# A change to a kernel

A Trainium2 kernel in Tile. Each change is traced through the code before it is run; then its result is given, and at the end why.

## The inputs

From the reference program:

~~~python
D_MODEL = 1024
BATCH = 1
SEQ = 1024
DEPTH = 1
RET_HEADS = 4
RET_DK = 256
RET_DV = 512
RET_CHUNK = 128
RET_QK_W = RET_HEADS * RET_DK
RET_V_W = RET_HEADS * RET_DV
ATT_GROUPS = ((128, 1), (512, 4), (2048, 16))
N_ATT_GROUPS = len(ATT_GROUPS)
ATT_HEADS_PER_GROUP = 4
ATT_HEAD_DIM = 128
ATT_GROUP_W = ATT_HEADS_PER_GROUP * ATT_HEAD_DIM
N_ATT_HEADS = N_ATT_GROUPS * ATT_HEADS_PER_GROUP
REL_BUCKETS = 32
REL_MAX_DIST = 2048
D_FF = 4 * D_MODEL
N_BRANCHES = 2
RMS_EPS = 1e-6
GN_EPS = 1e-5
ROPE_BASE = 10000.0
IN_SIZES = ([RET_QK_W, RET_QK_W, RET_V_W, RET_V_W]
            + [ATT_GROUP_W] * (3 * N_ATT_GROUPS)
            + [D_MODEL] * N_BRANCHES)
IN_COLS = sum(IN_SIZES)
IN_OFFSETS = [sum(IN_SIZES[:i + 1]) for i in range(len(IN_SIZES) - 1)]
kernel_name = "hybrid_retention_dilated_attn_block"
_drawn_inputs = setup_inputs
def setup_inputs(seed: int = 0) -> dict:
    key = jax.random.key(seed)
    ks = jax.random.split(key, 18)
    nrm = jax.random.normal
    f32 = jnp.float32
    return {
        "x": nrm(ks[0], (BATCH, SEQ, D_MODEL), f32),
        "c": nrm(ks[1], (BATCH, D_MODEL), f32),
        "w_ada": nrm(ks[2], (DEPTH, D_MODEL, 6 * D_MODEL), f32) * D_MODEL ** -0.5,
        "b_ada": nrm(ks[3], (DEPTH, 6 * D_MODEL), f32) * 0.02,
        "norm1_g": 1.0 + 0.02 * nrm(ks[4], (DEPTH, D_MODEL), f32),
        "w_in": nrm(ks[5], (DEPTH, D_MODEL, IN_COLS), f32) * D_MODEL ** -0.5,
        "rel_bias": nrm(ks[6], (REL_BUCKETS, N_ATT_HEADS), f32) * 0.5,
        "ret_gn_g": 1.0 + 0.02 * nrm(ks[7], (DEPTH, RET_V_W), f32),
        "ret_gn_b": 0.02 * nrm(ks[8], (DEPTH, RET_V_W), f32),
        "w_ret_out": nrm(ks[9], (DEPTH, RET_V_W, D_MODEL), f32) * RET_V_W ** -0.5,
        "w_att_out": nrm(ks[10], (DEPTH, ATT_GROUP_W, D_MODEL), f32) * ATT_GROUP_W ** -0.5,
        "w_o": nrm(ks[11], (DEPTH, D_MODEL, D_MODEL), f32) * D_MODEL ** -0.5,
        "norm2_g": 1.0 + 0.02 * nrm(ks[12], (DEPTH, D_MODEL), f32),
        "w_ff1": nrm(ks[13], (DEPTH, D_MODEL, D_FF), f32) * D_MODEL ** -0.5,
        "w_ff2": nrm(ks[14], (DEPTH, D_FF, D_MODEL), f32) * D_FF ** -0.5,
        "norm_f_g": 1.0 + 0.02 * nrm(ks[15], (D_MODEL,), f32),
    }
def setup_inputs(seed=0):
    import zlib
    import numpy as np
    out = dict(_drawn_inputs(seed))
    spreads = {}
    factors = {'norm1_g': 5.291,
     'ret_gn_g': 21.418,
     'ret_gn_b': 21.525,
     'norm2_g': 13.749,
     'norm_f_g': 21.063,
     'rel_bias': 14.762}
    for name, (base, spread) in spreads.items():
        noise = np.random.default_rng([zlib.crc32(name.encode()), seed]).standard_normal(out[name].shape)
        drawn = base * np.exp(spread * noise) if base else spread * noise
        out[name] = __import__('jax').numpy.asarray(drawn.astype(out[name].dtype))
    for name, factor in factors.items():
        out[name] = (out[name] * factor).astype(out[name].dtype)
    return out
~~~

## The kernel

This version passes the check below. Parts that the changes do not touch are left out, as marked.

~~~python
import itertools
import math
from contextlib import ExitStack
import numpy as np
import concourse.bass as bass
import concourse.tile as tile
from concourse import mybir
from concourse._compat import with_exitstack
F32 = mybir.dt.float32
F32R = mybir.dt.float32r
AF = mybir.ActivationFunctionType
ALU = mybir.AluOpType
AX = mybir.AxisListType
P = 128
D = 1024
S = 1024
NK = D // P
H = 4
C = 128
NC = S // C
# ... lines 21 to 33 left out
CS_ONE = 140
CS_MH = 141
CS_W = 149
# ... lines 37 to 42 left out
VC_W = 104
class Steps:
# ... lines 45 to 49 left out
        self.marks.append(sum(len(loads) for loads, _, _ in self.steps))
    def add(self, body, loads=(), manual=False):
        self.steps.append((list(loads), body, manual))
    def run(self, pre):
# ... lines 54 to 57 left out
        def issue(hold=None):
            state["hold"] = hold or state["hold"]
            while state["issued"] < min(state["hold"], state["used"] + self.depth):
                i = state["issued"]
                raw = self.pool.tile([P, 1024], F32, tag="raw", name=f"raw{i}")
                src = flat[i][0]
                nc.sync.dma_start(raw if len(src.shape) == 2 else raw.rearrange("p (a b) -> p a b", a=src.shape[1]), src)
                raws[i] = raw
                state["issued"] += 1
# ... lines 67 to 106 left out
def block_kernel(ctx, tc, io, stop=None, dbg=None):
    nc = tc.nc
    ctx.enter_context(tc.manual_schedule())
    def fv(t):
        return t.bitcast(F32)
    dram = ctx.enter_context(tc.tile_pool(name="dram", bufs=1, space=bass.MemoryType.DRAM))
    cst = ctx.enter_context(tc.tile_pool(name="cst", bufs=1))
    wraw = ctx.enter_context(tc.tile_pool(name="wraw", bufs=3))
    whl = ctx.enter_context(tc.tile_pool(name="whl", bufs=3))
# ... lines 116 to 127 left out
    def ps_s(name, shape=(P, 512)):
        return PS["p"].tile(list(shape), F32, tag="s", bufs=PS["n"], name=name)
    vec = cst.tile([P, VC_W], F32, name="vec")
    ct = cst.tile([P, CS_W], F32, name="ct")
    mods = cst.tile([P, 48], F32, name="mods")
    a1 = cst.tile([P, NK], F32, name="a1")
    a2 = cst.tile([P, NK], F32, name="a2")
    dsh = cst.tile([P, NK // 2], F32, name="dsh")
    pad = cst.tile([P, 2 * NK], F32, name="ng2")
    ng2 = pad[:, :NK]
    gnt = cst.tile([P, 64], F32, name="gnt")
    gnv = gnt[:, :32], gnt[:, 32:]
    ident = ct[:, CS_ID:CS_ID + P]
    ones = ct[:, CS_ONE:CS_ONE + 1]
    mhalf = ct[:, CS_MH:CS_MH + 8]
    SH1, SC1, G1, SH2, SC2, G2 = (8 * i for i in range(6))
    steps = Steps(nc, wraw, 3)
    def split_w(raw):
        hi = whl.tile([P, 1024], F32R, tag="wh", name=raw.name + "h")
        lo = whl.tile([P, 1024], F32R, tag="wl", name=raw.name + "l")
        nc.scalar.copy(hi, raw)
# ... lines 149 to 151 left out
    def mm3(outs, w, xs, first, last, skip=False):
        wh, wl = w
        for o, (xh, xl) in zip(outs, xs):
            nc.tensor.matmul(o, wl, xh, start=first, stop=False, skip_group_check=skip)
        for o, (xh, xl) in zip(outs, xs):
            nc.tensor.matmul(o, wh, xl, start=False, stop=False, skip_group_check=skip)
        for o, (xh, xl) in zip(outs, xs):
            nc.tensor.matmul(o, wh, xh, start=False, stop=last, skip_group_check=skip)
# ... lines 160 to 164 left out
    class Blocks:
# ... lines 166 to 170 left out
        def prep(self, *items):
            for q, n in items:
# ... lines 173 to 184 left out
                kind = self.slots.pop(0)
                t = self.place(kind, f"{self.name}w{q}{n}")
                nc.scalar.copy(t[:, :512], src)
# ... lines 188 to 195 left out
        def mm(self, q, n, ms=range(4)):
# ... lines 197 to 200 left out
            if ps[bank] is None:
                ps[bank] = ps_s(f"{self.name}p{q}{bank}")
# ... lines 203 to 206 left out
            if ms[-1] == 3 and self.kept(kind):
                self.slots.append(kind)
        def post(self, q, n):
            a, d, b, c = self.ps[q]
            if n == "11":
                self.t[q] = self.temps(f"{self.name}t{q}")
                nc.scalar.copy(self.t[q][0], a)
                return
            u, v = self.t[q]
            if n == "s1":
                nc.scalar.copy(v, d)
                self.held.add(q)
            elif n == "s2" and q in self.held:
# ... lines 220 to 222 left out
            elif n == "s2":
# ... lines 224 to 226 left out
            elif n == "12":
                self.out(q, "11", a)
            elif n == "22":
                self.out(q, "21", c, u)
            elif n == "s4":
                self.out(q, "12", u, d)
        def run(self, items, sums, before=lambda q, n: None, after=lambda q, n: None, ahead=()):
            items_ahead = lambda i: i + 1 < len(items) and items[i + 1][1] in ahead
            for i, (q, n) in enumerate(items):
                before(q, n)
                self.mm(q, n)
                if n in ahead:
                    self.post(q, n)
                while sums and len(self.slots) > 1:
                    self.prep(sums.pop(0))
                if not items_ahead(i):
                    self.flush()
                if n not in ahead and n != "s1":
# ... lines 245 to 248 left out
    cb = right0.tile([P, 1024], F32, name="cb")
    hpool_ctx = ExitStack()
    hpool = hpool_ctx.enter_context(tc.tile_pool(name="hpool", bufs=1))
    hh = [hpool.tile([P, S], F32R, name=f"hh{k}") for k in range(NK)]
    hl = [hpool.tile([P, S], F32R, name=f"hl{k}") for k in range(NK)]
    def halves(h, l):
        return [(h[:, :512], l[:, :512]), (h[:, 512:], l[:, 512:])]
    hx = [halves(hh[k], hl[k]) for k in range(NK)]
    decay = right0.tile([P, H * C], F32, name="decay")
    cs = right0.tile([P, 2, S], F32, name="cossin")
    x_ctx = ExitStack()
    xpool = x_ctx.enter_context(tc.tile_pool(name="xpool", bufs=1, reuse_waits="tile"))
    def x4(name, dt=F32):
        return xpool.tile([P, 1024], dt, tag="x", bufs=26, name=name)
    xt = [x4(f"xt{k}") for k in range(NK)]
    rb1 = x4("rb1")
    onehot = [x4("onehot0"), x4("onehot1")]
    rows = [x4("rows"), onehot[1][:, 384:]]
# ... lines 267 to 277 stand in the diff
        for b in range(nb):
            nc.tensor.matmul(ss[:, b:b + 1], acc[:, b * P:(b + 1) * P], ones, start=True, stop=True)
        if meanwhile:
            meanwhile()
        return rstd_of(ss[:, :nb], name, pool)
    def rstd_of(ss, name, pool):
        nb = ss.shape[1]
        rs = pool.tile([P, 8], F32, tag="rs", bufs=2, name=name + "rs")
        nc.vector.tensor_scalar(rs[:, :nb], ss, 1.0 / D, RMS_EPS, op0=ALU.mult, op1=ALU.add)
        nc.gpsimd.tensor_tensor(rs[:, :nb], rs[:, :nb], mhalf[:, :nb], op=ALU.pow)
        return rs
    def rstd_bcast(rs, b0, nb, name):
        rb = ps_s(name + "rb")
        for b in range(nb):
            nc.tensor.matmul(rb[:, b * P:(b + 1) * P], rs[:, b0 + b:b0 + b + 1].to_broadcast([P, P]),
                             ident, start=True, stop=True)
        return rb[:, :nb * P]
# ... lines 295 to 301 stand in the diff
    def startup(issue, prepare, limits):
        limits = iter(limits)
        first["release"] = lambda: issue(next(limits))
        crow, orow = x4("crow")[:1], x4("orow")[:1, :P]
# ... lines 306 to 350 stand in the diff
            nc.sync.dma_start(bias_d[g][a], src.to_broadcast([P, 384]))
    def mod1(k, parts=(SC1, SH1)):
        for i in parts:
            i += k
            t = early[i]
            nc.vector.scalar_tensor_tensor(t, t, 1.0, cb, op0=ALU.mult, op1=ALU.mult, accum_out=mods[:, i:i + 1])
    def mod_prep(i):
        def prep(raw):
            nc.vector.scalar_tensor_tensor(raw, raw, 1.0, cb, op0=ALU.mult, op1=ALU.mult,
                                           accum_out=mods[:, i:i + 1])
            nc.vector.tensor_add(mods[:, i:i + 1], mods[:, i:i + 1], vec[:, VC_BADA + i:VC_BADA + i + 1])
# ... lines 362 to 380 stand in the diff
        for i in ks:
            mm3(outs, wk(w, order[i]), hx[order[i]], i == 0, i == NK - 1)
    def proj_gen(ps, w):
        for k in range(NK):
            proj_mm(ps, w, [k])
            yield
    def at(gen, n, call):
        for i, _ in enumerate(gen):
            if i == n:
                call()
            yield
    def drain(gen):
        for _ in gen:
            pass
    def weave(main, n, fill, m, lag=0, rest=True):
        done = 0
        for i, _ in enumerate(main):
# ... lines 398 to 413 left out
    R_SMALL = {"sm": ([P, C], F32, 1), "kh": ([P, 2, P], F32R, 1), "kl": ([P, 2, P], F32R, 1), "smh": ([P, C], F32R, 2),
               "sml": ([P, C], F32R, 2)}
    def r_small(n, name):
        if n in R:
            return R.pop(n)
        shape, dt, bufs = R_SMALL[n]
        return R["p"].tile(shape, dt, tag=n, bufs=bufs, name=n + name)
    def j_tile(i):
        return R["p"].tile([P, 2, 4, C], F32R, tag="j", bufs=3, name=f"j{i}")
# ... lines 423 to 433 left out
    def copy_block():
        if copies:
            d, src, n, j = copies.pop(0)
            nc.sync.dma_start(d[n][j], io[src][WB[n], j])
            if n == "s3":
                quarter_sums(d, io[src], j)
# ... lines 440 to 453 left out
    def gn_signs():
        for i, v in enumerate((VC_GNG, VC_GNB)):
            nc.vector.tensor_copy(gnv[i][:, :16], vec[:, v:v + 16])
            nc.vector.tensor_scalar_mul(gnv[i][:, 16:], vec[:, v:v + 16], -1.0)
# ... lines 458 to 464 left out
    NG = H * NC
    qk_d = [dram.tile([P, 4, S], F32, name=f"qkd{h}") for h in range(H)]
    v_d = [dram.tile([P, NC, 2, DV], F32, name=f"vd{h}") for h in range(H)]
    def fetch_qk(i):
        h, c = divmod(i, NC)
        if i > 1:
            hd["qk", i] = R["p"].tile([P, 4, C], F32, tag="qk", bufs=4, name=f"qk{h}{c}")
            nc.sync.dma_start(hd["qk", i], qk_d[h][:, :, c * C:(c + 1) * C])
        elif i == 0:
            t = whl.tile([P, 1024], F32, tag="wl", name="qk01").rearrange("p (a b c) -> p a b c", a=2, b=4)
            for j in range(2):
                hd["qk", j] = t[:, j]
                nc.sync.dma_start(t[:, j], qk_d[0][:, :, j * C:(j + 1) * C])
    def fetch_v(i):
        h, c = divmod(i, NC)
# ... lines 480 to 488 left out
    def jit_qk(i):
        src = hd["qk", i]
        if i > 1:
            t = R.pop("j") if "j" in R else j_tile(i)
# ... lines 493 to 495 left out
        nc.scalar.copy(t[:, 0], src)
        nc.gpsimd.tensor_sub(t[:, 1], src, fv(t[:, 0]))
        hd["j", i] = t
    def s_kt(i):
        p = R["p"]
        g = i
        h, c = divmod(g, NC)
        t = hd["j", g]
        ps = ps_s(f"sT{h}{c}")
        for i in range(2):
            nc.tensor.matmul(ps[:, :2 * C], t[:, 0, 2 + i, :], t[:, :, i, :], start=i == 0, stop=False,
                             skip_group_check=True)
            nc.tensor.matmul(ps[:, :C], t[:, 1, 2 + i, :], t[:, 0, i, :], start=False, stop=i == 1,
                             skip_group_check=True)
        pk = ps_s(f"kT{h}{c}", (P, 2, P)) if c < NC - 1 else None
        if pk is not None:
# ... lines 512 to 514 left out
    def s_halves(g):
        h, c = divmod(g, NC)
        ps, pk = hd.pop(("sk", g))
        if pk is not None:
            kd = ct[:, CS_KDEC + h:CS_KDEC + h + 1]
# ... lines 520 to 524 left out
        nc.scalar.copy(sm, ps[:, :C])
        nc.vector.tensor_add(sm, sm, ps[:, C:2 * C])
        nc.vector.tensor_mul(sm, sm, decay[:, h * C:(h + 1) * C])
        hd["s", g] = (smh, sml)
        def rest():
            nc.scalar.copy(smh, sm)
            return lambda: nc.vector.tensor_sub(sml, sm, fv(smh))
        return rest
    def on_T(h, c):
        po = ps_s(f"oT{h}{c}", (P, 4, P))
        on = hd["o", h, c]
        if c == 0:
            hd["on", h] = [etile(f"on{h}{e}") for e in range(4)]
        for e in range(4):
            nc.tensor.transpose(po[:, e, :], on[:, e * P:(e + 1) * P], ident)
        for e in range(4):
            nc.scalar.copy(hd["on", h][e][:, c * C:(c + 1) * C], po[:, e, :])
# ... lines 542 to 556 left out
    def norm_bias(g):
        h, c = divmod(g, NC)
# ... lines 559 to 562 left out
    def normed(g):
        h, c = divmod(g, NC)
        po, _, gr = hd["o", h, c]
        nb = hd.pop("nb")
        on = R["p"].tile([P, DV], F32, tag="on", bufs=2, name=f"onm{h}{c}")
        nc.scalar.activation(on, po, AF.Identity, scale=gr, bias=nb)
        hd["o", h, c] = on
    def silu(h, e):
        hd["srg", h, e] = etile(f"srg{h}{e}")
        nc.scalar.activation(hd["srg", h, e], flat(hd["rgp"]), AF.Silu)
    def chunk(h, c, ahead, w=None):
        p = R["p"]
        g = NC * h + c
# ... lines 576 to 579 left out
        if g == 2:
            first["release"]()
# ... lines 582 to 586 left out
        if c % 4 == 0:
            if g > 0:
                silu(*divmod(g // 4 - 1, 2))
            hd["rgw"] = hd.pop("w")
            hd["rgp"] = ps_mm(f"rg{h}{c}")
        ks = ((0, 1, 2, 3), (4, 5), (6,), (7,))[c] if g < 4 else range(2 * (c % 4), 2 * (c % 4) + 2)
        early = int(c % 4 > 0)
# ... lines 594 to 601 left out
        elif g + 2 < NG:
# ... lines 603 to 607 left out
        if c < NC - 1:
# ... lines 609 to 612 left out
        gates(ks[:early])
        if c == 0:
            nc.vector.tensor_copy(flat(st), flat(kv))
        elif c < NC - 1:
            nc.vector.scalar_tensor_tensor(flat(st), flat(st), float(GAMMA[h] ** C), flat(kv),
# ... lines 618 to 624 left out
        po = ps_s(f"o{h}{c}")
# ... lines 626 to 630 left out
        if c < NC - 1:
            nc.scalar.copy(flat(sh), flat(kv if c == 0 else st))
# ... lines 633 to 636 left out
        if c % 4 == 0:
            gates(ks[early if g else 2:])
        if g > 1:
            on_T(*divmod(g - 2, NC))
        if c % 4:
            gates(ks[early:])
# ... lines 643 to 647 left out
        nc.vector.tensor_add(gr, ba[:, 1:2], ct[:, CS_EPS + h:CS_EPS + h + 1])
        nc.gpsimd.tensor_tensor(gr, gr, mhalf[:, 0:1], op=ALU.pow)
        hd["o", h, c] = po, ba, gr
        if low:
            low()
        if c < NC - 1:
            nc.vector.tensor_sub(flat(sl), flat(st), fv(flat(sh)))
        ahead(2)
        if gated:
            u_gated(h - 1, c - 2)
        if g == 0:
            jit_qk(g + 2)
        if g == NG - 1:
            norm_bias(g)
            normed(g)
            silu(h, 1)
    def wsplit(ap):
        return ap, split_w
    va_d = [dram.tile([S, 512], F32, name=f"vad{g}") for g in range(3)]
    aq_d = {(p, g, a): dram.tile([P, S], F32, name=f"aqd{p}{g}{a}") for p in range(2) for g in range(3) for a in range(2)}
    h12_d = [dram.tile([P, 2, 512], F32, name=f"h12d{m}") for m in range(4)]
    av = {}
# ... lines 670 to 686 stand in the diff
                t = x4(f"avo{g}{c}")
# ... lines 688 to 711 stand in the diff
                        if k + 2 < NK:
                            mod1(k + 2)
                    elif k + 2 < NK:
                        mod1(k + 2, (SC1,))
                        h1_low(k + 1)
                        mod1(k + 2, (SH1,))
                    else:
# ... lines 719 to 725 stand in the diff
                    for g in range(3):
                        nc.sync.dma_start(brow_d[g], bias_cut(rows, g)[:12])
                    avb_load(0)
                    avb_load(1)
                    for j in range(2):
                        avb_fetch(4, j)
                if k == 5:
                    for j in range(2):
                        avb_sum(j, "s1")
                    avb_load(2)
                    avb_load(3)
                if k == NK - 1:
                    for m in range(4):
                        nc.sync.dma_start(h12_d[m][:, 0], fv(hh[2 * m][:, 512:]))
                        nc.sync.dma_start(h12_d[m][:, 1], fv(hl[2 * m][:, 512:]))
                    sh = mods[:, SH1:SH1 + NK].rearrange("p (m j) -> p m j", j=2)
                    nc.vector.tensor_sub(dsh1, sh[:, :, 0], sh[:, :, 1])
        return body
    XA = {}
    for m in range(4):
        XA["11", m] = hh[2 * m][:, :512], hl[2 * m][:, :512]
        XA["21", m] = hh[2 * m + 1][:, :512], hl[2 * m + 1][:, :512]
        XA["22", m] = hh[2 * m + 1][:, 512:], hl[2 * m + 1][:, 512:]
        XA["t4", m] = hh[2 * m][:, 512:], hl[2 * m][:, 512:]
    def sums_of_h(name):
        low = None
        for m in range(4):
            k = 2 * m + 1
            e, o = xt[2 * m], xt[k]
            e0, e1, o0, o1 = e[:, :512], e[:, 512:], o[:, :512], o[:, 512:]
            sh = mods[:, SH1 + k:SH1 + k + 1]
# ... lines 757 to 759 left out
            elif name == "t3":
                r = e1
                nc.vector.scalar_tensor_tensor(r, e1, dsh1[:, m:m + 1], o1, op0=ALU.add, op1=ALU.subtract)
            elif name == "t2":
# ... lines 764 to 768 left out
            if name != "t4":
                t = x4(f"xa{name}{m}", F32R)
# ... lines 771 to 774 left out
            nc.scalar.copy(hi, r)
# ... lines 776 to 778 left out
    ABW = io["w_av"]
    def avb_tile(n, part, name):
        if n in (2, 4, 6) or n > 11:
            return x4(name, F32R)
        return whl.tile([P, 1024], F32R, tag="w" + part, name=name)
    def avb_load(m):
        AB["w", m] = x4(f"abr{m}")
# ... lines 786 to 799 left out
    def avb_fetch(i, j):
        n = ABSEQ[i]
        raw = AB["w", i, j] = cs[:, j] if n == "s3" else x4(f"abr{n}{j}")
# ... lines 803 to 805 left out
    def avb_split(m, j=None):
        n = m if j is None else 2 * m + j
        sign = 1.0 if j is None else float(VPLAN[ABSEQ[m]][1])
        if j is not None and ABSEQ[m] in ("s1", "s2", "s4"):
            raw = AB["s", j]
        else:
            raw = AB.pop(("w", m) if j is None else ("w", m, j))
        hi, lo = avb_tile(n, "h", f"abh{n}"), avb_tile(n, "l", f"abl{n}")
        nc.scalar.activation(hi, raw, AF.Copy, scale=sign)
# ... lines 815 to 819 left out
        if j is not None and ABSEQ[m] in ("s1", "s2"):
            avb_sum(j, {"s1": "s2", "s2": "s4"}[ABSEQ[m]])
    def avb_mm(i, m):
# ... lines 823 to 830 left out
        for p in range(4):
            if m == 0 and i > 0:
                avb_post(i - 1, p)
            if new and m == 0:
                AB["ps", bank, p] = ps_s(f"av{bank}{p}")
            xh, xl = (z[:, p * P:p * P + P] for z in XA[x, m])
            mm3([AB["ps", bank, p]], (xh, xl), [(wh, wl)], new and m == 0, m == 3, True)
    def avb_post(i, p):
        n = ABSEQ[i]
        ps = AB["ps", VPLAN[n][2], p]
        if n == "11":
            AB["r", p] = x4(f"abr{p}")
        r1, r2 = (AB["r", p][:, 512 * j:512 * j + 512] for j in range(2))
        if n in ("11", "s2"):
            nc.scalar.copy(r1, ps)
# ... lines 846 to 851 left out
        elif n == "s3":
            nc.vector.tensor_sub(r2, r2, ps)
        elif n == "22":
# ... lines 855 to 859 left out
        nc.sync.dma_start(va_d[int(blk[0])][c * C:(c + 1) * C], r1 if n == "s4" else r2)
    def av_blocks(ahead):
        def tables():
            nc.sync.dma_start(cs, io["cossin"])
            nc.sync.dma_start(decay, io["decay"])
# ... lines 865 to 897 left out
        src = io[{"g": "w_gate2", "a": "w_aq", "s": "w_rg2"}.get(pair[0]) or f"w_r{pair[1]}"]
# ... lines 899 to 902 left out
            r = wraw.tile([P, 1024], F32, tag="raw", name=f"wa{q}{part}")
        nc.sync.dma_start(r, src[2 * i + part - 1])
        BA.raw[q, part] = r
    def a_place(kind, name):
        return x4(name, F32R) if kind == "x" else whl.tile([P, 1024], F32R, tag=kind, name=name)
# ... lines 908 to 942 left out
    def rotate(q):
        _, t, h = PAIRS[q]
        u, v = BA.t[q]
        for hf in range(2):
            hs = slice(512 * hf, 512 * hf + 512)
# ... lines 948 to 958 left out
    def queries_keys(ahead):
# ... lines 960 to 970 left out
        def after(q, n):
# ... lines 972 to 984 left out
            if n == ORDER[-1] and PAIRS[q][0] == "r":
                while turns:
                    drain(turns.pop())
# ... lines 988 to 994 left out
        while turns:
            drain(turns.pop())
# ... lines 997 to 1010 left out
        lo, hi, sign = V["w", i, j], v_place(i, "h", j), float(VPLAN[VSEQ[i][1]][1])
        nc.scalar.activation(hi, fv(lo), AF.Copy, scale=sign)
# ... lines 1013 to 1015 left out
        lo, hi, sign = V.pop(("low", i, j))
# ... lines 1017 to 1032 left out
        ps = V["ps", VPLAN[n][2], p]
# ... lines 1034 to 1046 left out
            t = wraw.tile([P, 2, DV], F32R, tag="raw", name=f"vo{i}{p}")
# ... lines 1048 to 1125 left out
    A = {}
# ... lines 1127 to 1195 left out
        hi, lo = ring(f"kh{pair}{g}{a}"), ring(f"kl{pair}{g}{a}")
        src, h_, l_ = by_blocks(ps, g), shaped(hi, g), shaped(lo, g)
# ... lines 1198 to 1200 left out
    def scores_gen(pair, g, a):
# ... lines 1202 to 1205 left out
        for bank in SB[g]:
            ps = ps_s(f"sc{pair}{g}{a}{bank[0]}")
            col = 0
# ... lines 1209 to 1330 left out
    PT = {
# ... lines 1332 to 1339 left out
        for i, (q, half, k) in enumerate(bank):
# ... lines 1341 to 1347 left out
    def pv_mm(g, a, bank, pt, acc, seen):
        ph, pl = pt
        runs = []
        for i, (q, half, k) in enumerate(bank):
# ... lines 1352 to 1355 left out
        for i, q, k, n in runs:
# ... lines 1357 to 1360 left out
            first = bk not in seen
# ... lines 1362 to 1402 left out
    def weave_pv(main, n, pair, *groups):
        parts, waits = sum(4 * len(PT[g]) for g in groups), 2 * len(groups) + 1
        heavy = max(1.0, (parts - waits) / max(1, n - waits))
        total = parts + waits * (heavy - 1)
        done = share = 0
        for wait in pv(pair, *groups):
# ... lines 1409 to 1489 left out
        ps = ps_mm("gate9")
# ... lines 1491 to 1515 left out
    def k4_mm(ps, w, f, xs, ks=range(4)):
# ... lines 1517 to 1549 left out
        src = y_d[:, YB.index(b)] if b in YB else yt_d[b]
# ... lines 1551 to 1588 left out
        lo, hi = Q["w", i, s], r_place(i, "h", s)
# ... lines 1590 to 1598 left out
        hi, lo = Q["w", i, p // 2]
# ... lines 1600 to 1603 left out
        ps = Q["ps", RPLAN[n][2], p]
# ... lines 1605 to 1625 left out
    def r_final(blk, p):
        i, hf = 2 * p + int(blk[0]) - 1, int(blk[1]) - 1
        hs = slice(512 * hf, 512 * hf + 512)
        m, ga = G[1, i][:, hs], Q["ga", blk, p // 2][:, p % 2]
        if blk == "21":
            nc.vector.scalar_tensor_tensor(ga, Q["ps", "a", p], -1.0, ga, op0=ALU.mult, op1=ALU.mult)
# ... lines 1632 to 1691 left out
    def x1_load(f, src=None):
# ... lines 1693 to 1695 left out
    def norm_acc(x, f, key, pool):
# ... lines 1697 to 1701 left out
        else:
            sq = pool.tile([P, 512], F32, tag="nsq", bufs=2, name=f"sq{key}{f}")[:, :n]
            nc.scalar.activation(sq, x, AF.Square)
            (nc.vector if f == 7 else nc.gpsimd).tensor_add(G["acc", key], G["acc", key], sq)
    def wo_step(hf, f):
        def body(w):
# ... lines 1708 to 1716 left out
            hs = slice(512 * hf, 512 * hf + 512)
# ... lines 1718 to 1743 left out
            nc.vector.scalar_tensor_tensor(t, t, a2[:, k:k + 1], G["rb"], op0=ALU.mult, op1=ALU.mult)
# ... lines 1745 to 1765 left out
            t = wraw.tile([P, 1024], F32, tag="raw", name=f"w1r{q}{part}")
# ... lines 1767 to 1769 left out
        BF.raw[q, part] = t
# ... lines 1771 to 1814 left out
    def x_split(name, m, src, pool, tag, bufs, k=None):
# ... lines 1816 to 1825 left out
        nc.scalar.activation(hi, src, AF.Identity, bias=sh)
# ... lines 1827 to 1832 left out
            nc.vector.scalar_tensor_tensor(t, t, a2[:, k:k + 1], G["rb"], op0=ALU.mult, op1=ALU.mult)
# ... lines 1834 to 1904 left out
        for part in (1, 2):
# ... lines 1906 to 1967 left out
        lo = B["x", i, j]
        hi = G["p"].tile([P, S], F32R, tag="g1", bufs=8, name=f"b{i}{j}h")
# ... lines 1970 to 1988 left out
        hi, lo = mh(f"w2h{i}{p}"), mh(f"w2l{i}{p}")
        b_split(hi, lo, src)
        B["w", i, p] = hi, lo
    def b_mm(i, p):
        c, n = SEQ[i]
        bank = PLAN[n][1]
        if n in ("11", "s1", "12"):
            B["ps", bank, p] = ps_s(f"f2{bank}{i}{p}")
        ps, (wh, wl) = B["ps", bank, p], B["w", i, p]
# ... lines 1998 to 2000 left out
    def b_post(i, p):
# ... lines 2002 to 2004 left out
        g = mods[:, G2 + f:G2 + f + 1] if sign > 0 else ng2[:, f:f + 1]
        nc.vector.scalar_tensor_tensor(x, B["ps", bank, p], g, x, op0=ALU.mult, op1=ALU.add)
    def second_ahead(n):
        if n == "11":
            nc.vector.tensor_scalar_mul(ng2, mods[:, G2:G2 + NK], -1.0)
            b_load(0)
            b_raw(0, "21", 0)
        elif n == "s1":
# ... lines 2013 to 2016 left out
        elif n == "s3":
# ... lines 2018 to 2020 left out
        elif n == "12":
            for p in range(4):
                b_w(1, p)
        elif n == "22":
            b_load(1)
    def ff2_blocks(ahead):
        for i, (c, n) in enumerate(SEQ):
# ... lines 2028 to 2037 left out
            if i == len(SEQ) - 2:
                first["release"]()
            for p in range(4):
# ... lines 2041 to 2045 left out
                if B["post"]:
                    b_post(*B["post"].pop())
                B["post"].append((i, p))
                if i == len(SEQ) - 1 and p == 1:
                    b_flush()
                    ahead(1)
        b_flush()
        b_post(*B["post"].pop())
    def a_prep(t):
        def prep(raw):
            hi, lo = b_tiles(f"a{t}")
            nc.scalar.copy(hi, raw)
# ... lines 2058 to 2060 left out
    def ff2(c, j):
        def body(w):
            xs = [halves(*M["a", 4 * c + k]) for k in range(4)]
            for f in range(2):
                i = 2 * j + f
                ps = [ps_s(f"f2{c}{i}{hf}") for hf in range(2)]
                k4_mm(ps, w, f, xs)
                for hf in range(2):
                    x = G["x1", i][:, 512 * hf:512 * hf + 512]
                    nc.vector.scalar_tensor_tensor(x, ps[hf], mods[:, G2 + i:G2 + i + 1], x, op0=ALU.mult, op1=ALU.add)
# ... lines 2071 to 2073 left out
    def last_prep(j):
        def prep(raw):
            for f in range(2):
                src = raw[:, 512 * f:512 * f + 512]
                hi, lo = mh(f"wlh{j}{f}"), mh(f"wll{j}{f}")
                nc.scalar.copy(hi, src)
# ... lines 2080 to 2082 left out
    def ff2_last(r, j):
        t0, n = RUNS[r]
        hs = slice(t0, t0 + n)
        def body():
            for i in (2 * j, 2 * j + 1):
                ps = ps_s(f"f2l{r}{i}")[:, :n]
                for k in range(4):
                    hi, lo = M["a", nff - 4 + k]
                    mm3([ps], wk(WL[i], k), [(hi[:, hs], lo[:, hs])], k == 0, k == 3)
                x = G["x1", i][:, hs]
                nc.vector.scalar_tensor_tensor(x, ps, mods[:, G2 + i:G2 + i + 1], x, op0=ALU.mult, op1=ALU.add)
# ... lines 2094 to 2111 left out
    def fin_rows(r):
        G["rs", r] = rstd_rows(G["acc", f"nf{r}"], f"nf{r}", G["mp"])
    def fin_bcast(r):
        G["rb", r] = rstd_bcast(G["rs", r], 0, RUNS[r][1] // P, f"nf{r}")
    def fin_out(r, tiles):
        t0, n = RUNS[r]
        hs = slice(t0, t0 + n)
        for i in tiles:
# ... lines 2120 to 2122 left out
            nc.vector.scalar_tensor_tensor(o[:, i % 2, :], G["x1", i][:, hs], vec[:, VC_NF + i:VC_NF + i + 1],
                                           G["rb", r], op0=ALU.mult, op1=ALU.mult)
            if i % 2 == 1:
                nc.sync.dma_start(io["out"][i - 1:i + 1].rearrange("f p t -> p f t")[:, :, hs], o)
# ... lines 2127 to 2132 left out
        return t.rearrange("p (f t) -> p f t", f=2)
    nff = DFF // P
    steps.add(ff1, manual=True)
    steps.add(ff2_blocks, manual=True)
    behind = []
    for c in range(2 * NS, 7):
        for j in range(4):
            steps.add(ff2(c, j), [wsplit(io["w_ff2"][4 * (c - 2 * NS) + j])] + behind)
            behind = [(a_d[4 * c + 4 + j], a_prep(4 * c + 4 + j))]
    for r in range(3):
        for j in range(4):
            steps.add(ff2_last(r, j), behind + [(io["w_ff2"][28 - 8 * NS + j], last_prep(j))] if r == 0 else [])
            behind = []
    steps.run(startup)
    mh_ctx.close()
    gate_ctx.close()
    right_ctx.close()
    PS["ctx"].close()
# ... lines 2151 to 2156 stand in the diff
    return np.ascontiguousarray(t).reshape(n // P, P, -1)
def _k4(w):
    k = w.shape[0]
    t = w.reshape(k // 512, 4, P, 4, 2, P).transpose(0, 3, 2, 4, 1, 5)
    return np.ascontiguousarray(t).reshape(k // 512 * 4, P, 1024)
def _quads(w):
    k = w.shape[0]
    t = w.reshape(k // 1024, 4, 2, P, 2, 2, 2, P).transpose(0, 6, 2, 4, 3, 5, 1, 7)
    return np.ascontiguousarray(t).reshape(-1, P, 1024)
def _blocks(w):
    t = _quads(w).reshape(2, 4, 2, P, 1024).transpose(1, 3, 0, 2, 4)
    return np.ascontiguousarray(t.reshape(4, P, 4, 1024).transpose(0, 2, 1, 3))
def _vblocks(w):
    t = w.reshape(4, 2, P, 2, 2, 512).transpose(4, 1, 2, 3, 0, 5)
    return np.ascontiguousarray(t.reshape(4, P, 4, 1024).transpose(0, 2, 1, 3))
def _vcols(w, width):
    n = w.shape[1] // width
    kk = 1024 // width
    t = w.reshape(NK // kk, kk, P, n, width).transpose(3, 0, 2, 1, 4)
    return np.ascontiguousarray(t).reshape(n * (NK // kk), P, 1024)
def _vec(v):
    return np.asarray(v).reshape(-1, P).T
def _constants():
    f = np.float32
    half = 128
    inv = (f(10000.0) ** (-np.arange(half, dtype=f) / f(half))).astype(f)
    ang = inv[:, None] * np.arange(S, dtype=f)[None, :]
    cossin = np.stack([np.cos(ang), np.sin(ang)], axis=1).astype(f)
    cst = np.zeros((P, CS_W), f)
    decay = np.zeros((P, H * C), f)
    cst[:, CS_ID:CS_ID + P] = np.eye(P, dtype=f)
    i = np.arange(C, dtype=np.float64)
    for h in range(H):
        lg = math.log(GAMMA[h])
        decay[:, h * C:(h + 1) * C] = \
            np.where(i[None, :] >= i[:, None], np.exp(-lg * (i[:, None] + 1)), 0.0) / 16.0
        cst[:, CS_KDEC + h] = np.exp(lg * (C - 1 - i)) / 16.0
        cst[:, CS_EPS + h] = GN_EPS * np.exp(-2 * lg * (i + 1))
    cst[:, CS_ONE] = 1.0
    cst[:, CS_MH:CS_MH + 8] = -0.5
    def bucket(d):
        large = 16 + (np.log(np.maximum(d, 1).astype(f) / f(16)) / f(math.log(2048 / 16)) * f(16)).astype(np.int32)
        return np.where(d < 16, d, np.minimum(large, 31))
    onehot = np.zeros((33, 3, 384), f)
    y = np.arange(384)
    m = 255 - y
    for g, (win, dil) in enumerate(GROUPS):
        if g < 2:
            ok, dist = (m >= 0) & (m <= 128), np.clip(m, 0, 128) * dil
        else:
            ok, dist = (m >= 0) & (m <= 127) & (m % 2 == 0), np.clip(m, 0, 127) // 2 * dil
        onehot[bucket(dist), g, y] = 1.0
        onehot[32, g, ~ok] = NEG
    return {"cossin": cossin, "cst": cst, "decay": decay, "onehot": onehot.reshape(33, -1)}
def pack(x, c, w_ada, b_ada, norm1_g, w_in, rel_bias, ret_gn_g, ret_gn_b,
         w_ret_out, w_att_out, w_o, norm2_g, w_ff1, w_ff2, norm_f_g):
    A = np.asarray
    w = A(w_in)[0]
    att = w[:, 6144:10752].reshape(1024, 3, 3, 512)
    rg = w[:, 4096:6144].reshape(1024, 4, 512)
    gates = lambda js: np.concatenate([w[:, 10752 + P * j:10752 + P * j + P] for j in js], axis=1)
# ... lines 2218 to 2225 stand in the diff
        "rel_bias": A(rel_bias),
        "w_rq": _pairs(w[:, 0:1024]),
        "w_rk": _pairs(w[:, 1024:2048]),
        "w_rv": _vblocks(w[:, 2048:4096]),
        "w_rg": _cols(rg[:, :, :256].reshape(1024, 1024)),
        "w_rg2": _pairs(rg[:, :, 256:].reshape(1024, 1024)),
        "w_aq": _pairs(att[:, :, 0].reshape(1024, 1536)),
        "w_ak": _cols(att[:, :, 1].reshape(1024, 1536)),
        "w_av": _vcols(att[:, :, 2].reshape(1024, 1536), 512),
        "w_gate": _cols(gates(i for c in COVER for i in c)),
        "w_gate2": _pairs(gates(GATES)),
        "w_ret_out": _blocks(A(w_ret_out)[0]),
        "w_att_out": _k4(A(w_att_out)[0]),
        "w_o": _cols(A(w_o)[0]),
        "w_ff1": _pairs(A(w_ff1)[0]),
        "w_ff2": _k4(A(w_ff2)[0, 3072:]),
        "w_ff2s": _quads(A(w_ff2)[0, :3072]),
    }
    a.update(_constants())
    return a
def kernel(**inputs):
# ... lines 2247 to 2250 left out
    arrays, io = {}, {}
    for name, a in packed.items():
        arrays[f"in_{name}_dram"] = a
        io[name] = nc.dram_tensor(f"in_{name}_dram", a.shape, mybir.dt.from_np(a.dtype), kind="ExternalInput").ap()
    io["out"] = nc.dram_tensor("out_0_dram", (NK, P, S), F32, kind="ExternalOutput").ap()
    with tile.TileContext(nc) as tc:
        block_kernel(tc, io)
    r = _run(nc, [arrays], core_ids=[0])
    out = r.results[0]["out_0_dram"].reshape(D, S)
    return np.ascontiguousarray(out.T).reshape(1, S, D)
~~~

## The check

Each version is built for the chip and then run in the instruction-level simulator with its race detector on. The run must end, and the outputs must be finite and agree with the reference within bounds. A version can fail by a data race, a semaphore race, a deadlock, NaN or inf, wrong values, a read of memory that it has not written, or a refusal by the build. The simulator fills memory that was never written with NaN and refuses most reads of bytes that still belong to an earlier tile. Tile gives a tile its slot at its first write; tiles of one tag take their slots in the order in which the code first writes them, while other ready work may be reordered; a deadlock over slots is found when the kernel is built. The race detector takes semaphore waits and drains, with what follows from them, as order. Queue order serves between TensorE's matmuls and transposes, except in the row-tile case below; on another engine it does not order a compute instruction's write after an earlier compute instruction's read, whatever the distance. It also counts as data races, when nothing orders them, two engines on one PSUM bank and 32-partition quadrant, reads included; two matmuls from different row tiles of one tiling mode into one bank and quadrant; and two Pool instructions in which different Q7 cores both read or both write the same 16 partitions, the cores being counted from each operand's start partition. A wait on an engine's compute instruction covers its earlier compute instructions. Most reads of SBUF or PSUM bytes last written under another tensor's name are refused, padding included.

## Change 1, to the kernel above

~~~diff
--- before.py
+++ after.py
@@ -267,11 +267,14 @@
     brow_d = [dram.tile([12, 384], F32, name=f"browd{g}") for g in range(3)]
     bias_d = [[dram.tile([P, 384], F32, name=f"biasd{g}_{a}") for a in range(4)] for g in range(3)]
     early = {}
-    def early_load(k):
-        for i in (SC1 + k, SH1 + k):
+    def early_load(k, parts=(SC1, SH1)):
+        for i in parts:
+            i += k
             early[i] = x4(f"em{i}")
             nc.sync.dma_start(early[i], io["w_ada"][i])
-        nc.sync.dma_start(xt[k], io["xT"][k])
+    def xt_load(k, j):
+        hs = slice(512 * j, 512 * j + 512)
+        nc.sync.dma_start(xt[k][:, hs], io["xT"][k][:, hs])
     def rstd_rows(acc, name, pool, meanwhile=None):
         nb = acc.shape[1] // P
         ss = ps_s(name + "ss")
@@ -295,7 +298,7 @@
     bs1 = xpool.tile([P, NK], F32, name="bs1")
     rel = xpool.tile([P, 12], F32, name="rel")
     dsh1 = xpool.tile([P, NK // 2], F32, name="dsh1")
-    ss1 = xpool.tile([P, NK], F32, name="ss1")
+    ccol = xpool.tile([P, NK], F32, name="ccol")
     first = {"lows": []}
     def bias_cut(t, g):
         return t[0][:, 384 * g:384 * g + 384] if g < 2 else t[1][:, :384]
@@ -306,45 +309,66 @@
         nc.vector.memset(rel[32:33], 1.0)
         nc.vector.memset(orow, 1.0)
         nc.sync.dma_start(crow, io["c"])
-        xn = [x4(f"xn{b}") for b in range(NC)]
-        for b in range(NC):
-            nc.sync.dma_start(xn[b], io["x"][b])
-            if b == 1:
-                nc.sync.dma_start(rel[:32], io["rel_bias"])
-                for g in range(3):
-                    nc.sync.dma_start(bias_cut(onehot, g)[:33], io["onehot"][:, 384 * g:384 * g + 384])
-            if b == 4:
-                nc.sync.dma_start(ct, io["cst"])
-                nc.sync.dma_start(vec, io["vec"])
+        for t, src in ((ccol, "ccol"), (ct, "cst"), (vec, "vec"), (rel[:32], "rel_bias")):
+            nc.sync.dma_start(t, io[src])
+        for g in range(3):
+            nc.sync.dma_start(bias_cut(onehot, g)[:33], io["onehot"][:, 384 * g:384 * g + 384])
+        first["sq"] = [x4(f"n1sq{i}") for i in range(NK // 2)]
+        early_load(0, (SC1,))
         for k in range(NK):
-            early_load(k)
-            if k in (0, 1, 3):
-                issue((k + 3) // 2)
+            xt_load(k, 0)
+        early_load(0, (SH1,))
+        issue(1)
+        for k in range(NK):
+            xt_load(k, 1)
         for j in range(2):
             pc = ps_s(f"pc{j}")
             nc.tensor.matmul(pc, orow, crow[:, j * 512:(j + 1) * 512], start=True, stop=True)
             nc.scalar.activation(cb[:, j * 512:(j + 1) * 512], pc, AF.Silu)
-        for b in range(NC):
-            nc.scalar.activation(xn[b], xn[b], AF.Square, accum_out=ss1[:, b:b + 1])
+        nc.scalar.activation(ccol, ccol, AF.Silu)
+        mod1(0, (SC1,))
+        pb = [ps_s(f"pb{g}")[:12, :384] for g in range(3)]
         for g in range(3):
-            bias_rows(g)
-        rs = rstd_of(ss1, "n1", xpool)
-        mod1(0)
+            nc.tensor.matmul(pb[g], rel[:33], bias_cut(onehot, g)[:33], start=True, stop=True)
+        warm = xpool.tile([P, NK], F32, name="warm")
+        nc.gpsimd.tensor_tensor(warm, ones.to_broadcast([P, NK]), mhalf, op=ALU.pow)
+        for k in range(NK):
+            x_square(k, 0)
+            if k % 2:
+                x_sum(k // 2, 0)
         nc.vector.tensor_scalar_add(bs1, vec[:, VC_BADA + SC1:VC_BADA + SC1 + NK], 1.0)
-        h1_mods(0)
-        first["rb"] = [rstd_bcast(rs, 4 * j, 4, f"n1{j}") for j in range(2)]
+        h1_a(0)
+        rs = rstd_of(first["ss", 0], "n1", xpool)
+        for g in range(3):
+            nc.scalar.copy(bias_cut(rows, g)[:12], pb[g])
         prepare(1)
-        for j in range(2):
-            h1_scale(0, j)
-        mod1(1, (SC1,))
-        h1_low(0)
-        first["lows"].pop(0)()
-        mod1(1, (SH1,))
-    def bias_rows(g):
-        ps = ps_s(f"pb{g}")[:12, :384]
-        nc.tensor.matmul(ps, rel[:33], bias_cut(onehot, g)[:33], start=True, stop=True)
-        r = bias_cut(rows, g)[:12]
-        nc.scalar.copy(r, ps)
+        first["rb"] = [rstd_bcast(rs, 0, 4, "n10")]
+        mod1(0, (SH1,))
+        h1_sh(0)
+        for k in range(4):
+            x_square(k, 1)
+        h1_scale(0, 0)
+        x_sum(0, 1)
+        h1_low(0, 0)
+        for k in range(1, NK):
+            early_load(k)
+            if k in (2, 4):
+                issue(k // 2 + 1)
+    def x_square(k, j):
+        nc.scalar.activation(first["sq"][k // 2][:, 512 * (k % 2):512 * (k % 2) + 512],
+                             xt[k][:, 512 * j:512 * j + 512], AF.Square)
+    def x_sum(i, j):
+        t = first["sq"][i]
+        nc.vector.tensor_add(t[:, :512], t[:, :512], t[:, 512:])
+        if i == 0:
+            first["ss", j] = ps_s(f"n1{j}ss")[:, :4]
+        for b in range(4):
+            nc.tensor.matmul(first["ss", j][:, b:b + 1], t[:, b * P:b * P + P], ones, start=i == b == 0,
+                             stop=i == NK // 2 - 1, skip_group_check=True)
+    def mod_rows(i, col):
+        for j in range(NK):
+            nc.tensor.matmul(first["md"][:, col:col + 1], early[i][:, j * P:j * P + P], ccol[:, j:j + 1],
+                             start=j == 0, stop=j == NK - 1)
     def bias_out(g):
         for a in range(4):
             src = brow_d[g][4 * g + a:4 * g + a + 1]
@@ -362,19 +386,26 @@
         return prep
     def mod_load(i):
         return io["w_ada"][i], mod_prep(i)
-    def h1_mods(k):
+    def h1_sh(k):
         sh = mods[:, SH1 + k:SH1 + k + 1]
         nc.vector.tensor_add(sh, sh, vec[:, VC_BADA + SH1 + k:VC_BADA + SH1 + k + 1])
+    def h1_a(k):
         nc.vector.scalar_tensor_tensor(a1[:, k:k + 1], mods[:, SC1 + k:SC1 + k + 1], bs1[:, k:k + 1],
                                        vec[:, VC_N1 + k:VC_N1 + k + 1], op0=ALU.add, op1=ALU.mult)
+    def h1_mods(k):
+        h1_sh(k)
+        h1_a(k)
+    def half(j):
+        return slice(0, S) if j is None else slice(512 * j, 512 * j + 512)
     def h1_scale(k, j=None):
-        ts = slice(0, S) if j is None else slice(512 * j, 512 * j + 512)
+        ts = half(j)
         t = xt[k][:, ts]
         nc.vector.scalar_tensor_tensor(t, t, a1[:, k:k + 1], rb1 if j is None else first["rb"][j],
                                        op0=ALU.mult, op1=ALU.mult)
         nc.scalar.activation(hh[k][:, ts], t, AF.Identity, bias=mods[:, SH1 + k:SH1 + k + 1])
-    def h1_low(k):
-        nc.vector.scalar_tensor_tensor(hl[k], xt[k], mods[:, SH1 + k:SH1 + k + 1], fv(hh[k]),
+    def h1_low(k, j=None):
+        ts = half(j)
+        nc.vector.scalar_tensor_tensor(hl[k][:, ts], xt[k][:, ts], mods[:, SH1 + k:SH1 + k + 1], fv(hh[k][:, ts]),
                                        op0=ALU.add, op1=ALU.subtract)
     def proj_mm(ps, w, ks=range(NK), order=range(NK)):
         outs = ps if isinstance(ps, list) else [ps[:, 0, :], ps[:, 1, :]]
@@ -670,17 +701,12 @@
     def av_k(g, k, w):
         ws = slice((k % 2) * 512, (k % 2) * 512 + 512)
         if k == 0:
-            av[g] = [ps_s(f"av{g}{c}") for c in range(NC)]
-        if g == 0:
-            parts = ((hh, 0), (hl, 0), (hh, 1)) if k == 0 else ((hh, 1), (hh, 0), (hl, 0))
-            groups = (parts[:1], parts[1:2], parts[2:]) if k == 0 else (parts[:2], parts[2:])
-        else:
-            parts = ((hh, 1), (hh, 0), (hl, 0))
-            groups = (parts,)
-        for group in groups:
+            return av_start(g, w)
+        parts = ((hh, 1), (hh, 0), (hl, 0))
+        for group in (parts[:2], parts[2:]):
             for c in range(NC):
                 for x, j in group:
-                    nc.tensor.matmul(av[g][c], x[k][:, c * C:(c + 1) * C], w[j][:, ws], start=k == 0 and (x, j) == parts[0],
+                    nc.tensor.matmul(av[g][c], x[k][:, c * C:(c + 1) * C], w[j][:, ws], start=False,
                                      stop=k == NK - 1 and (x, j) == parts[2], skip_group_check=True)
         for c in range(NC) if k == NK - 1 else ():
             if c % 2 == 0:
@@ -688,24 +714,59 @@
             o = t[:, DV * (c % 2):DV * (c % 2) + DV]
             nc.scalar.copy(o, av[g][c])
             nc.sync.dma_start(va_d[g][c * C:(c + 1) * C], o)
+    def av_start(g, w):
+        av[g] = []
+        def part(half, x, j):
+            if len(av[g]) == 4 * half:
+                av[g] += [ps_s(f"av{g}{4 * half + c}") for c in range(4)]
+            for c in range(4 * half, 4 * half + 4):
+                nc.tensor.matmul(av[g][c], x[0][:, c * C:(c + 1) * C], w[j][:, :512], start=(x, j) == (hh, 0), stop=False,
+                                 skip_group_check=True)
+        part(0, hh, 0)
+        for k in range(4, NK):
+            x_square(k, 1)
+        x_sum(1, 1)
+        part(0, hl, 0)
+        first["lows"].pop(0)()
+        x_sum(2, 1)
+        part(0, hh, 1)
+        x_sum(3, 1)
+        rs = rstd_of(first["ss", 1], "n1", xpool)
+        first["md"] = ps_s("md")
+        mod_rows(SC1 + 1, 1)
+        first["rb"].append(rstd_bcast(rs, 0, 4, "n11"))
+        mod_rows(SH1 + 1, 0)
+        for j, rb in enumerate(first["rb"]):
+            nc.scalar.copy(rb1[:, 512 * j:512 * j + 512], rb)
+        h1_scale(0, 1)
+        nc.vector.tensor_copy(mods[:, SH1:SH1 + 2 * NK].rearrange("p (a b) -> p a b", b=NK)[:, :, 1], first["md"][:, :2])
+        h1_mods(1)
+        h1_low(0, 1)
+        for x, j in ((hh, 0), (hl, 0), (hh, 1)):
+            part(1, x, j)
     def split_first(raw):
         hi = whl.tile([P, 1024], F32R, tag="wh", name=raw.name + "h")
         lo = whl.tile([P, 1024], F32R, tag="wl", name=raw.name + "l")
-        nc.scalar.copy(hi, raw)
-        first["lows"].append(lambda: nc.vector.tensor_sub(lo, raw, fv(hi)))
+        for j in (None,) if "split" in first else (0, 1):
+            ts = half(j)
+            nc.scalar.copy(hi[:, ts], raw[:, ts])
+            first["lows"].append(lambda ts=ts: nc.vector.tensor_sub(lo[:, ts], raw[:, ts], fv(hi[:, ts])))
+        first["split"] = True
         return hi, lo
     split_first.weight = True
     def av_first(kk):
         def body(ahead, w):
             for k in (2 * kk, 2 * kk + 1):
                 if k == 0:
-                    for j, rb in enumerate(first["rb"]):
-                        nc.scalar.copy(rb1[:, 512 * j:512 * j + 512], rb)
-                if k % 2 == 0:
+                    av_k(0, k, w)
+                elif k % 2 == 0:
                     ahead(1)
                 if k + 1 < NK:
-                    h1_mods(k + 1)
+                    if k > 0:
+                        h1_mods(k + 1)
                     h1_scale(k + 1)
+                    if k == 0:
+                        ahead(1)
                     if first["lows"]:
                         first["lows"].pop(0)()
                         h1_low(k + 1)
@@ -719,7 +780,8 @@
                         h1_low(k + 1)
                 if k in (6, 7):
                     avb_split(k - 6)
-                av_k(0, k, w)
+                if k > 0:
+                    av_k(0, k, w)
                 if k == 3:
                     first["release"]()
                 if k == 4:
@@ -2151,6 +2213,8 @@
 def _cols(w):
     k, n = w.shape
     return np.ascontiguousarray(w.reshape(k // P, P, n // P, P).transpose(2, 1, 0, 3)).reshape(n // P, P, -1)
+def _rows(t):
+    return t.reshape(P, NK, P).transpose(2, 1, 0).reshape(P, D)
 def _pairs(w):
     k, n = w.shape
     t = w.reshape(k // 256, 2, P, n // 256, 2, P).transpose(3, 4, 2, 1, 0, 5)
@@ -2218,8 +2282,9 @@
     a = {
         "xT": np.ascontiguousarray(A(x)[0].T).reshape(NK, P, S),
         "c": A(c).reshape(1, D),
-        "x": A(x)[0].reshape(NC, P, D),
-        "w_ada": np.ascontiguousarray(A(w_ada)[0].T).reshape(48, P, D),
+        "ccol": np.ascontiguousarray(A(c).reshape(NK, P).T),
+        "w_ada": np.ascontiguousarray([_rows(t) if i in (1, 9) else t for i, t in
+                                       enumerate(A(w_ada)[0].T.reshape(48, P, D))]),
         "vec": np.ascontiguousarray(np.concatenate(
             [_vec(A(norm1_g)[0]), _vec(A(norm2_g)[0]), _vec(A(norm_f_g)), _vec(A(b_ada)[0]),
              _vec(A(ret_gn_g)[0]), _vec(A(ret_gn_b)[0])], axis=1)),
~~~

### Trace

1. Hunks in order.
 - `early_load` gains `parts` and loses the `xt` load; `xt_load` moves 512-column halves.
 - `ss1` becomes `ccol` [128,8].
 - `startup` drops `xn`, adds four `n1sq` tiles (tag "x", 26 slots), `warm`, three live `pb` banks and half-wise norms; `x_square`, `x_sum` and `mod_rows` are new.
 - `h1_mods` splits into `h1_sh` and `h1_a`; `h1_low` takes a half.
 - `av_k` sends k=0 to `av_start`, with banks in two sets of four.
 - `split_first` halves the first weight.
 - `av_first` reorders k=0.
 - Packing: `ccol` added, `x` dropped, `w_ada` blocks 1 and 9 rearranged.

2. Is the norm right? `xt[k][p,t]` is x[t,128k+p]. `x_square(k,0)` fills half k%2 of `sq[k//2]`; after odd k, `x_sum` adds the halves and matmuls `t[:, b*P:b*P+P]` against `ones`, so column b gets sums for tokens 128b..128b+127. `start=i == b == 0` chains: true only at i=0, b=0. By the Trainium skill's PSUM page, that clears the whole bank's written bits, so b=1..3 at i=0 overwrite and i=1..3 add. Stop is at i=3. All four columns hold complete sums, and `rstd_of` takes nb=4 and writes and reads only those columns of `rs`. `rstd_bcast(rs,0,4)` spreads them over 512 columns. Correct for both halves.

3. Is `xt` changed before it is squared? `h1_scale(0,0)` overwrites `xt[0][:, :512]` after `x_square(0,0)`. The second half is squared for k=0..3 in `startup` and for k=4..7 in `av_start`; `h1_scale(0,1)` and `h1_scale(1)` follow. The squares see raw x. Reuse of `sq[0]` and `sq[1]` for half 1 comes after `x_sum(0..1,0)` in code, and Tile orders the write behind those reads.

4. Packing against `mod_rows`. Block t[p,d] is w[d,128i+p]. `_rows` gives r[q,128j+p] = w[128j+q,128i+p]. `ccol[q,j]` = silu(c[128j+q]), since `A(c).reshape(NK, P).T` feeds an in-place Silu. The product summed over j gives output p, as needed. Column 1 is SC1+1=9 and column 0 is SH1+1=1; blocks (1,9) match. Column 1's group is finished before column 0's start clears the bits, so its data stays. The copy targets `mods[:, SH1:SH1 + 2 * NK]` viewed as (2,8), index 1: columns 1 and 9, from md columns 0 and 1. Right order.

5. Does an old-layout user of blocks 1 or 9 remain? `mod1(1, ...)` is gone from `startup`; `av_first` calls `mod1(k + 2)` from 2. `h1_mods(1)` runs once, in `av_start`, because the loop now asks `k > 0`. For k=0, `h1_a(0)` follows `bs1` and `mod1(0, (SC1,))`; `h1_sh(0)` follows `mod1(0, (SH1,))`. Each bias is added once.

6. Tag "x", in first-write order: orow, crow, onehot 0 and 1, em8, eight xt, em0, four sq, rows = 19. Early tiles em9, em1, em10, em2, em11, em3, em12 reach 26. The next five, em4, em13, em5, em14, em6, can take orow, crow, onehot0, em8 and em0, all last read in `startup`. em15 takes sq0 after `x_sum(0,1)`; em7 needs sq1 after `x_sum(1,1)`, or another freed tile. rb1 follows with sq2, sq3, em9 or em1. Can em7's DMA hold up what frees sq1? `x_sum(1,1)` needs half-1 squares, whose xt loads were queued earlier, and `part(0, hh, 0)` needs raw0, from `issue(1)`, also earlier. raw1 and raw2 go out at k=2 and k=4, ahead of em15 and em7. No cycle. em9 and em1, read by `mod_rows`, are the first two of the batch and need no late release.

7. PSUM tag "s". The removed line held eight `av` tiles at once, so eight slots are available. Startup writes pc0, pc1, pb0..2, ss0, n10rb, ss1: eight. `part(0)` needs four and md and n11rb two more; pc0, pc1, pb0..2 and ss0 are exactly six, and their readers are all in `startup`. Then live: four av, n10rb, ss1, md, n11rb. `part(1)` needs four: ss1 is last read by `rstd_of`, md by `tensor_copy`, both rb by the rb1 copies and `h1_scale(0, 1)`. All of these precede `part(1, x, j)`, and none waits on it. Tight but no cycle.

8. Weight halves. `prepare(1)` queues two lows for raw0, with `ts=ts` bound. `av_start` pops half 0 after `part(0, hl, 0)` and before `part(0, hh, 1)`, which reads `w[1][:, :512]`: written. At k=0, `ahead(1)` appends raw1's low behind half 1; the pop runs raw0's half 1, needed at k=1 (`ws` 512..1024). At k=1 the pop is raw1's low, needed at k=2. At k=2 `ahead(1)` adds raw2's low and pops it. k=3 finds none and takes the `elif`. k=6 handles raw3's turn the same way; at k=7 `k + 1 < NK` is false and nothing is pending. One wording correction: raw2 serves k=4 and raw3 serves k=6, with kk one ahead, so raw3's low is popped at k=4 and the list is empty by k=6.

9. Are hh, hl and rb1 written before reads? `part(0, hl, 0)` reads columns 0..511 from `h1_low(0, 0)`; `part(1)` reads 512..1023, written by `h1_scale(0, 1)` and `h1_low(0, 1)` just before. Start is on (hh,0), first in both sets, one bank per c. Both rb1 halves are copied before `h1_scale(1)`.

10. Operands and engines. `warm` on Pool reads `ones` and `mhalf` in SBUF, all from partition 0 with the same cores, and is read by nobody. `h1_scale(0, j)` has one PSUM tensor input, as VectorE allows. ACT and DVE both read rb[1]; Tile serializes two engines' same-bank accesses within a tensor. Two `rs` tiles share a name, but `abr{p}` and `abr{m}` already repeat names in the passing code, and bufs=2 gives each its slot. Space grows by one 32-byte column tile; the total cannot be formed.

11. Removed `io["x"]` and `bias_rows` have no other printed user; left-out lines cannot be checked.

12. No fault found. The riskiest new access is `part(1)`'s first write to the last four PSUM slots; it is closed by the `nc.scalar.copy(rb1[...], rb)` copies, `h1_scale(0, 1)` and the md `tensor_copy` standing before it. The forecast is a pass, with residual risk in slot scheduling around em7.

Verdict before the run: it passes the check (chance of passing: 87 in 100).

### Result

The version passed the check. It also gave the right result on a Trainium2 chip.

## Why change 1 passed

A near version deadlocked:

~~~text
DeadlockException: Deadlock detected!
Tile raw3_608 (needed by I-609, InstDMACopy from kernel.py::64) is waiting for a slot of tag 'raw' of pool 'wraw' (bufs=3); all of that tag's slots are held by raw0_297, raw1_315, raw2_325.
Tile n1sq2_283 (needed by I-370, InstActivation from kernel.py::358) is waiting for a slot of tag 'x' of pool 'xpool' (bufs=26); all of that tag's slots are held by em0_295, em10_311, em11_317, em12_321, em13_327, em14_331, em15_335, em1_309, em2_313, em3_319, em4_323, em5_329, em6_333, em7_337, em9_307, n1sq0_281, n1sq1_282, onehot1_117, xt0_107, xt1_108, xt2_109, xt3_110, xt4_111, xt5_112, xt6_113, xt7_114.
[cut]
~~~

From that version to this one:

~~~diff
--- before.py
+++ after.py
@@ -322,8 +322,4 @@
         for k in range(NK):
             xt_load(k, 1)
-        for k in range(1, NK):
-            early_load(k)
-            if k in (2, 4):
-                issue(k // 2 + 1)
         for j in range(2):
             pc = ps_s(f"pc{j}")
@@ -355,4 +351,8 @@
         x_sum(0, 1)
         h1_low(0, 0)
+        for k in range(1, NK):
+            early_load(k)
+            if k in (2, 4):
+                issue(k // 2 + 1)
     def x_square(k, j):
         nc.scalar.activation(first["sq"][k // 2][:, 512 * (k % 2):512 * (k % 2) + 512],
~~~

The place most easily broken is the order in which tag "x" hands out its 26 slots (`bufs=26`). Before the batch `for k in range(1, NK): early_load(k)`, the first writes are crow, orow, onehot0, onehot1, em8, eight xt, em0, four sq and rows: 19. The 14 early tiles bring this to 33, so seven need a freed slot. crow, orow, onehot0, em8 and em0 are finished with in `startup`. `x_sum(0, 1)` frees sq0 there, and `x_sum(1, 1)` frees sq1 in `av_start`.

The near version ran that loop before the `pc` loop, so the early tiles took slots ahead of the squares: 14 tiles, then 14 early ones, then sq0 and sq1 make 30. Four (crow, orow, onehot0, em8) were released, leaving the 26 holders printed: 15 em, 8 xt, onehot1, n1sq0 and n1sq1. n1sq2 found none. The held tiles' later readers stand behind the norm, which needs n1sq2; that circle is likely, as the message is cut. raw3's wait on raw0 to raw2 is likely a consequence.

The deciding rule is the stated one, that slots go by first write in code order, with the 26 from the code. Placing the loop after `h1_low(0, 0)` lets sq2, sq3 and rows be written first.

The trace in hindsight. The forecast was right. Step 6 decided it: its 19 tiles, the seven that fill 26, and the five released ones recount correctly, as do its em15 and em7 takers. It looked for a cycle over the same tag, but the reverse of the near version's: there a square waited for slots that the early tiles held, while step 6 asks whether an early tile, em7, can wait for a square's slot.

Step 8 is false at "k=6 handles raw3's turn the same way": raw3's low is appended and popped at k=4. The same step then corrects this. Its outcome rests on the left-out behaviour of `ahead`.

Step 7's eight slots are inferred from the removed line, since the pool's size is left out; six new tiles against six finished ones recounts correctly. The result settles the slot doubts of steps 6 and 7 and the values of steps 2 to 5.

To carry over. When loads of long-lived tiles move within a tag whose slots go by first write, count the tag in code order up to each short-lived tile, and check that the reads that would free a slot do not themselves wait for the tile which needs it.
